# A change to a kernel

A Trainium2 kernel in Tile for eight cores. Each change is traced through the code before it is run; then its result is given, and at the end why.

## The inputs

From the reference program:

~~~python
D_MODEL = 2048
BATCH = 1
SEQ = 256
DEPTH = 2
SB_HEADS = 8
SB_HEAD_DIM = 128
SB_WIDTH = SB_HEADS * SB_HEAD_DIM
QUERY_BLOCK = 128
SSM_WIDTH = D_MODEL // 4
SSM_GROUP = 16
SSM_GROUPS = SSM_WIDTH // SSM_GROUP
SSM_STATE = 64
SCAN_CHUNK = 128
DT_MIN = 1e-3
DT_MAX = 1e-1
MEM_TOKENS = 256
MEM_HEADS = 4
MEM_HEAD_DIM = 128
MEM_WIDTH = MEM_HEADS * MEM_HEAD_DIM
N_BRANCHES = 3
IN_WIDTH = 3 * SB_WIDTH + SSM_WIDTH + MEM_WIDTH + N_BRANCHES * D_MODEL
D_FF = ((8 * D_MODEL + 3 * 256 - 1) // (3 * 256)) * 256
DN_ALPHA = (2 * DEPTH) ** 0.25
DN_BETA = (8 * DEPTH) ** -0.25
LN_EPS = 1e-5
kernel_name = "hybrid_sb_s5_mem_deepnorm"
~~~

The reference program's inputs, by name, type and shape, before any split over the cores:

~~~text
x: bfloat16 [1, 256, 2048]
mem: bfloat16 [1, 256, 2048]
w_in: bfloat16 [2, 2048, 10240]
b_in: bfloat16 [2, 10240]
sb_w_out: bfloat16 [2, 1024, 2048]
ssm_lambda_re: bfloat16 [2, 32, 64]
ssm_lambda_im: bfloat16 [2, 32, 64]
ssm_log_dt: bfloat16 [2, 32]
ssm_b_re: bfloat16 [2, 32, 64, 16]
ssm_b_im: bfloat16 [2, 32, 64, 16]
ssm_c_re: bfloat16 [2, 32, 16, 64]
ssm_c_im: bfloat16 [2, 32, 16, 64]
ssm_d: bfloat16 [2, 512]
ssm_w_glu: bfloat16 [2, 512, 1024]
ssm_w_out: bfloat16 [2, 512, 2048]
mem_w_kv: bfloat16 [2, 2048, 1024]
mem_w_out: bfloat16 [2, 512, 2048]
w_o: bfloat16 [2, 2048, 2048]
ln1_g: bfloat16 [2, 2048]
ln1_b: bfloat16 [2, 2048]
ffn_w_gate_up: bfloat16 [2, 2048, 11264]
ffn_w_down: bfloat16 [2, 5632, 2048]
ln2_g: bfloat16 [2, 2048]
ln2_b: bfloat16 [2, 2048]
~~~

## The kernel

This version passes the check below. Parts that the changes do not touch are left out, as marked.

~~~python
from contextlib import ExitStack
import concourse.bass as bass
import concourse.tile as tile
from concourse import mybir
BF = mybir.dt.bfloat16
F32 = mybir.dt.float32
I32 = mybir.dt.int32
AL = mybir.AluOpType
AF = mybir.ActivationFunctionType
X = mybir.AxisListType.X
ALL = ("core_a", "core_b", "hbm")
GROUPS = [list(range(8))]
D = 2048
ALPHA = 4.0 ** 0.25
EPS = 1e-5
FF = 5632
FFC = 704
TWO_PI = 6.2831845
INV_2PI = 0.15915494309189535
MAGIC = 12582912.0
SCALE = 128.0 ** -0.5
def input_shard_spec():
# ... lines 23 to 38 left out
def kernel(tc, ins, outs):
    nc = tc.nc
    V, S, PE, G, SP = nc.vector, nc.scalar, nc.tensor, nc.gpsimd, nc.sync
# ... lines 42 to 44 left out
    half = pid // 4
    with (
        nc.allow_non_contiguous_dma(reason="small parameter loads"),
        tc.sbuf_pool(name="const", bufs=1) as cp,
        tc.sbuf_pool(name="wts", bufs=1) as wp,
        tc.sbuf_pool(name="act", bufs=1) as ap,
        tc.sbuf_pool(name="tmp", bufs=2) as tp,
        tc.psum_pool(name="acc", bufs=6) as pacc,
        tc.psum_pool(name="ptr", bufs=2) as ptr,
    ):
        ctx = ExitStack()
        EN = mybir.EngineType
        ctx.enter_context(tc.manual_schedule(engines={EN.PE}))
        bulk = []
        DEPTH = 3
        def load1(dst, src):
            i = SP.dma_start(out=dst, in_=src)
            if len(bulk) >= DEPTH:
                tc.add_manual_dep(
                    i.ins, bulk[-DEPTH].ins.name,
                    mybir.DependencyInfo(mybir.DependencyClass.Sync, mybir.DependencyReason.DATA),
                    reason="few loads in flight",
                )
            bulk.append(i)
        def load(dst, src, step=None):
            n = dst.shape[1]
            step = step or n
            for k in range(0, n, step):
                load1(dst[:, k:k + step], src[:, k:k + step])
        def exchange(dst, src, stream, **pattern):
            with tc.collective(replica_groups=GROUPS, shared_outs=[dst], sems=1, stream=stream) as cc:
                inc = cc.remote_dma_broadcast_einops(dst, src, remote_sem=cc.sems[0], **pattern)
                cc.wait_inc(cc.sems[0], inc, acquire=[dst])
        def acc(name="acc"):
            return pacc.tile([128, 512], F32, name=name, tag="acc")
        xnat = ap.tile([128, 4, D], BF, name="xnat", tag="hbuf")
        boot = wp.tile([128, 2, 4096], BF, name="boot", tag="wdn")
# ... lines 82 to 84 left out
        ident = cp.tile([128, 128], BF, name="ident")
# ... lines 86 to 88 left out
        mth = cp.tile([128, 128], F32, name="mth")
# ... lines 90 to 92 left out
        jvi = cp.tile([128, 42], I32, name="jvi")
        G.iota(jvi[:, 0:9], pattern=[[1, 9]], base=0, channel_multiplier=0)
        G.iota(jvi[:, 9:42], pattern=[[1, 33]], base=-1, channel_multiplier=0)
        jv = cp.tile([128, 42], F32, name="jv")
        V.tensor_copy(jv[:], jvi[:])
        same = cp.tile([128, 8, 16], F32, name="same")
# ... lines 99 to 105 left out
        nhalf = cp.tile([128, 1], F32, name="nhalf")
        V.memset(nhalf[:], -0.5)
        ones = cp.tile([128, 1], F32, name="ones")
        V.memset(ones[:], 1.0)
        W = [dict(), dict()]
        def win(l):
            return ins["w_in"][l].rearrange("(k p) e -> p k e", p=128)
        def load_u(l):
            t = W[l]["u"] = wp.tile([128, 16, 64], BF, name="wu", tag="wu")
            load(t[:], win(l)[:, :, bass.ds(pid * 64 + 3072, 64)])
        def load_qkv(l, which):
            if "qkv" not in W[l]:
                W[l]["qkv"] = wp.tile([128, 3, 16, 128], BF, name="wqkv", tag="wqkv")
            for t in which:
                load(W[l]["qkv"][:, t], win(l)[:, :, bass.ds(pid * 128 + 1024 * t, 128)], 8)
        def load_kv(l):
            t = W[l]["kv"] = wp.tile([128, 16, 128], BF, name="wkv", tag="wkv")
            load(t[:], ins["mem_w_kv"][l].rearrange("(p k) e -> p k e", k=16))
        def load_qm(l):
            t = W[l]["qm"] = wp.tile([128, 16, 128], BF, name="wqm", tag="wqm")
            load(t[:], win(l)[:, :, bass.ds(head * 128 + 3584, 128)], 8)
        def load_gate(l, b):
            t = W[l][f"g{b}"] = wp.tile([128, 16, 256], BF, name=f"wg{b}", tag=f"wg{b}")
            load(t[:], win(l)[:, :, bass.ds(pid * 256 + 4096 + 2048 * b, 256)], 4)
        def load_small(l):
            w = W[l]
            blk = ap.tile([128, 40, 256], BF, name="wsmall", tag="hbuf")
            w["glu"] = blk[0:64, 0:8, :]
            glu = ins["ssm_w_glu"][l].rearrange("(r p) e -> p r e", p=64)
            load(blk[0:64, 0:8, 0:128], glu[:, :, bass.ds(head * 128, 128)])
            load(blk[0:64, 0:8, 128:256], glu[:, :, bass.ds(head * 128 + 512, 128)])
            w["sb"] = blk[:, 8:16, :]
            load(w["sb"], ins["sb_w_out"][l].rearrange("(k p) e -> p k e", p=128), 4)
            w["mem"] = blk[:, 20:24, :]
            load(w["mem"], ins["mem_w_out"][l].rearrange("(k p) e -> p k e", p=128))
            w["ssm"] = blk[:, 16:20, :]
            load(w["ssm"], ins["ssm_w_out"][l].rearrange("(k p) e -> p k e", p=128))
            w["o"] = blk[:, 24:40, :].rearrange("p (j n) e -> p j (n e)", j=2)
            for j in range(2):
                for n in range(0, D, 1024):
                    load1(w["o"][:, j, n:n + 1024], ins["w_o"][l][j * 128:j * 128 + 128, n:n + 1024])
        def load_gu(l, blocks):
            src = ins["ffn_w_gate_up"][l].rearrange("(k p) e -> p k e", p=128)
            for b in blocks:
                if b < 2:
                    for i, n in enumerate(("gate", "up")):
                        t = W[l][f"{n}{b}"] = wp.tile([128, 16, 256], BF, name=f"w{n}{b}", tag=("wga", "wg")[b] + str(i))
                        load(t[:], src[:, :, bass.ds(pid * FFC + FF * i + 256 * b, 256)], 4)
                else:
                    t = W[l]["gu2"] = wp.tile([128, 16, 384], BF, name="wgu2", tag="wqkv")
                    for i in range(2):
                        load(t[:, :, 192 * i:192 * i + 192], src[:, :, bass.ds(pid * FFC + FF * i + 512, 192)], 4)
        def load_down(l):
            t = W[l]["down"] = wp.tile([128, 6, D], BF, name="wdown", tag="wdn")
            src = ins["ffn_w_down"][l]
            for i in range(5):
                for n in range(0, D, 1024):
                    load1(t[:, i, n:n + 1024], src[i * 128:i * 128 + 128, n:n + 1024])
            load1(t[0:64, 5, :], src[640:704, :])
        P = [dict(), dict()]
        srow = cp.tile([4, 2 * 128 + 2], BF, name="srow")
        brow = boot[0:4, 1, :].rearrange("p (i c) -> p i c", i=2)
        cn = cp.tile([64, 2, 2, 2, 64], BF, name="cn")
        prow = cp.tile([18, 256], BF, name="prow")
        col = cp.tile([128, 2, 18], F32, name="col")
        lnp = cp.tile([128, 4, 2, 256], BF, name="lnp")
        LN = ("ln1_g", "ln2_g", "ln1_b", "ln2_b")
        def load_ssm_params():
            for i, n in enumerate(("ssm_lambda_re", "ssm_lambda_im")):
                SP.dma_start(out=srow[:, i * 128:i * 128 + 128], in_=ins[n].rearrange("l (q g) p -> (l q) (g p)", q=2))
            SP.dma_start(out=srow[:, 256:258], in_=ins["ssm_log_dt"].rearrange("l (q g) -> (l q) g", q=2))
            for i, n in enumerate(("ssm_b_re", "ssm_b_im")):
                SP.dma_start(out=brow[:, i], in_=ins[n].rearrange("l (q g) p c -> (l q) (g p c)", q=2))
            for i, n in enumerate(("ssm_c_re", "ssm_c_im")):
                SP.dma_start(out=cn[:, i, :, 0, :], in_=ins[n].rearrange("l g c p -> (g c) l p"))
        def load_params():
            b_in = ins["b_in"]
            G.memset(prow[:], 0.0)
            row = lambda r, n: prow[2 * r:2 * r + 2, 0:n]
            G.dma_start(out=row(0, 64), in_=b_in[:, bass.ds(pid * 64 + 3072, 64)])
            G.dma_start(out=row(2, 128), in_=b_in[:, bass.ds(pid * 128 + 1024, 128)])
            G.dma_start(out=row(1, 128), in_=b_in[:, bass.ds(pid * 128, 128)])
            for b in range(3):
                G.dma_start(out=row(4 + b, 256), in_=b_in[:, bass.ds(pid * 256 + 4096 + 2048 * b, 256)])
            G.dma_start(out=row(3, 128), in_=b_in[:, bass.ds(head * 128 + 3584, 128)])
            G.dma_start(out=row(7, 64), in_=ins["ssm_d"][:, :])
            G.dma_start(out=row(8, 128), in_=b_in[:, bass.ds(pid * 128 + 2048, 128)])
        def load_ln():
            for i, n in enumerate(LN):
                for l in range(2):
                    src = ins[n][l].rearrange("(c f) -> c f", c=8).unsqueeze(1).to_broadcast([8, 16, 256])
                    G.dma_start(out=lnp[:, i, l, :], in_=src)
        def prep_params():
            t = ptr.tile([128, 1024], BF, name="prt", tag="tr")
            for j in range(2):
                PE.transpose(t[:, j * 18:j * 18 + 18], prow[:, j * 128:j * 128 + 128], ident[0:18, 0:18])
            V.tensor_copy(col[:].rearrange("p j r -> p (j r)"), t[:, 0:36])
            V.tensor_scalar(col[:, :, 8:14], col[:, :, 8:14], 0.5, None, AL.mult)
            c = lambda r, l, j=0, n=128: col[0:n, j, 2 * r + l:2 * r + l + 1]
            for l in range(2):
                P[l].update(b_u=c(0, l, n=64), b_q=c(1, l), b_k=c(2, l), b_qm=c(3, l), d=c(7, l, n=64), b_v=c(8, l),
                            b_g=[[c(4 + b, l, j) for j in range(2)] for b in range(3)])
        def prep_ln():
            G.tensor_scalar(lnp[:, 0:2], lnp[:, 0:2], 0.5, None, AL.mult)
            for l in range(2):
                for i, n in enumerate(LN):
                    P[l][n] = lnp[:, i, l]
        pw = cp.tile([128, 3, 4, 9], F32, name="pw")
        cs = cp.tile([128, 2, 4, 42], F32, name="cs")
        sinS = cp.tile([128, 2, 4, 33], F32, name="sinS")
        bb = cp.tile([128, 2, 4, 16], F32, name="bb")
        mg = cp.tile([128, 4, 9], F32, name="mg")
        shared = {"pf": "mt2", "wr": "mt1", "turns": "mt0", "tag": "me", "tbg": "gl_th", "tav": "gl_y", "tbv": "gl_y2",
                  "bd": "mt1"}
        f = lambda nm, shape, dt=F32: tp.tile(shape, dt, name=f"sp_{nm}", tag=shared.get(nm, f"sp_{nm}"), bufs=1)
        def prep_scalars():
# ... lines 222 to 224 left out
            t = ptr.tile([128, 1024], BF, name="srt", tag="tr")
            rows = [srow[:, 0:128], srow[:, 128:256], drow[:].rearrange("r g p -> r (g p)"), srow[:, 0:128]]
            rows += [brow[:, i, c::16] for i in range(2) for c in range(16)]
            for n, s in enumerate(rows):
                PE.transpose(t[:, 4 * n:4 * n + 4], s, ident[0:4, 0:4])
            pf = f("pf", [128, 4, 36])
            V.tensor_copy(pf[:].rearrange("p r n -> p n r"), t[:, 0:144].rearrange("p (n r) -> p n r", r=4))
            lre, lim = pf[:, :, 0:1], pf[:, :, 1:2]
            bre, bim = pf[:, :, 4:20], pf[:, :, 20:36]
            dt = f("dt", [128, 4, 1])
            S.activation(dt[:], pf[:, :, 2:3], AF.Exp)
            ar, tr, t8 = f("ar", [128, 4, 1]), f("tr", [128, 4, 1]), f("t8", [128, 4, 1])
            V.tensor_mul(tr[:], lim, dt[:])
            V.tensor_mul(ar[:], lre, dt[:])
            V.tensor_scalar(tr[:], tr[:], INV_2PI, None, AL.mult)
            def wrap(x):
                n = tp.tile([128, 4, 42], F32, name="sp_wr", tag="mt1", bufs=1)
                n = n[:, :, 0:x.shape[2]]
                V.tensor_scalar(n, x, MAGIC, None, AL.add)
                V.tensor_scalar(n, n, MAGIC, None, AL.subtract)
                V.tensor_sub(x, x, n)
# ... lines 246 to 289 left out
        def prep_tables(l):
            p = P[l]
            L = slice(2 * l, 2 * l + 2)
            p["cos"], p["sinS"] = cs[:, 0, L, 9:42], sinS[:, :, L, :]
            decay = cp.tile([128, 2, 2, 17], F32, name="decay", tag="s_decay")
# ... lines 295 to 298 left out
            sw = tp.tile([128, 2, 2, 8, 64], BF, name="sw", tag="part", bufs=1)
# ... lines 300 to 302 left out
            ck = cp.tile([128, 2, 2, 9, 64], BF, name="ck", tag="s_ck")
            G.memset(ck[:], 0.0)
            def cplx(E, nm, dst, n, xr, xi, ar_, ai_, op):
                ta, tb = f("ta" + nm, [128, 2, 9, 16]), f("tb" + nm, [128, 2, 9, 16])
                E.tensor_tensor(ta[:, :, 0:n], xr, ar_, AL.mult)
                E.tensor_tensor(tb[:, :, 0:n], xi, ai_, AL.mult)
                for g in range(2):
                    for q in range(2):
                        c0 = (2 * q + g) * 16
                        E.tensor_tensor(dst[g * 64:g * 64 + 64, q, :, c0:c0 + 16],
                                        ta[g * 64:g * 64 + 64, q, 0:n], tb[g * 64:g * 64 + 64, q, 0:n], op)
# ... lines 314 to 319 left out
            for r in range(2):
                ct = ptr.tile([128, 1024], BF, name="ct", tag="tr")
# ... lines 322 to 337 left out
            wt = cp.tile([128, 16, 128], BF, name="wt", tag="s_wt")
            for hh in range(2):
                tps = ptr.tile([128, 1024], BF, name="wtp", tag="tr")
# ... lines 341 to 354 left out
            kp = cp.tile([128, 4, 64], BF, name="kp", tag="s_kp")
# ... lines 356 to 359 left out
        def XT(xT, k):
            return xT[:, :, (k % 2) * 8 + k // 2, :]
        def transpose_x(h):
            xT = ap.tile([128, 8, 16, 16], BF, name=f"xT{h}", tag=f"xT{h}", bufs=2)
            for j, copy in enumerate((V.tensor_copy, S.copy)):
                t = ptr.tile([128, 1024], BF, name="xt", tag="tr")
                for c in range(8):
                    k = 2 * c + j
                    PE.transpose(t[:, c * 128:(c + 1) * 128], xnat[:, h, k * 128:(k + 1) * 128], ident[:])
                copy(xT[:, :, j * 8:j * 8 + 8, :].rearrange("p r c t -> p c r t"),
                     t[:].rearrange("p (c r t) -> p c r t", c=8, r=8))
            return xT
        def transpose_mem(h):
            for b, copy in enumerate((V.tensor_copy, S.copy)):
                t = ptr.tile([128, 1024], BF, name="xt", tag="tr")
                for i in range(8):
                    PE.transpose(t[:, i * 128:(i + 1) * 128], xnat[:, 2 + h, b * 8 + i::16], ident[:])
                copy(memT[:, b * 8:b * 8 + 8, h * 128:(h + 1) * 128], t[:].rearrange("p (a c) -> p a c", a=8))
        xa = [None, None]
        class MemKV:
            def __init__(s, l):
                s.l = l
            def mm(s):
                ps = acc("kvps")
                for k in range(16):
                    PE.matmul(ps[:, 0:256], W[s.l]["kv"][:, k, :], memT[:, k, :], start=k == 0, stop=k == 15)
                mine = ap.tile([128, 256], BF, name="kvm", tag="kvm")
                S.copy(mine[:], ps[:, 0:256])
                s.every = ap.tile([128, 8, 256], BF, name="kva", tag="sg1")
                exchange(s.every[:], mine[:], "kv", repeat="R p f -> S p R f")
            def sel(s):
                l = s.l
                sel = ap.tile([128, 2, 256], BF, name="kvs", tag="kvs")
                V.tensor_copy(sel[:, 0:1, :], s.every[:, bass.ds(head, 1), :])
                V.tensor_copy(sel[:, 1:2, :], s.every[:, bass.ds(head + 4, 1), :])
                km = cp.tile([128, 256], BF, name=f"km{l}")
                G.tensor_copy(km[:], sel[:, 0, :])
                vm = cp.tile([128, 2, 128], BF, name=f"vm{l}")
                t = ptr.tile([128, 1024], BF, name="vmt", tag="tr")
                for b in range(2):
                    PE.transpose(t[:, b * 128:(b + 1) * 128], sel[:, 1, b * 128:(b + 1) * 128], ident[:])
                S.copy(vm[:].rearrange("p a b -> p (a b)"), t[:, 0:256])
                P[l]["km"], P[l]["vm"] = km, vm
        class Layer:
            def __init__(s, l):
                s.l, s.w, s.p = l, W[l], P[l]
                s.kT = ap.tile([128, 256], BF, name="kT", tag="kT")
                s.vn = ap.tile([128, 2, 128], BF, name="vn", tag="vn")
                s.last = None
        class Mix:
            def __init__(s, L, h, xT):
                s.L, s.l, s.h, s.xT, s.p, s.w = L, L.l, h, xT, L.p, L.w
                s.out = ap.tile([128, 256], BF, name="mixo", tag=f"mixo{h}")
                s.gt = ap.tile([128, 3, 2, 128], BF, name="gt", tag=f"gt{h}")
            def t(s, nm, shape, dt=F32):
                return tp.tile(shape, dt, name=nm, tag=nm, bufs=1)
            def th(s, nm, shape, dt=F32):
                return tp.tile(shape, dt, name=nm, tag=f"{nm}{s.h}", bufs=1)
            def u(s):
                s.u2 = u2 = tp.tile([128, 128], BF, name="u2", tag=f"u2{s.h}", bufs=1)
                ups = acc("ups")
                for k in range(16):
                    PE.matmul(ups[0:64, 0:128], s.w["u"][:, k, :], XT(s.xT, k), start=k == 0, stop=k == 15)
                S.activation(u2[0:64, :], ups[0:64, 0:128], AF.Identity, bias=s.p["b_u"])
                S.activation(u2[64:128, 1:128], ups[0:64, 0:127], AF.Identity, bias=s.p["b_u"])
                V.memset(u2[64:128, 0:128:8], 0.0)
            def sps(s):
                u2, p, h = s.u2, s.p, s.h
                sps = acc("sps")
                for q in range(2):
                    for r in range(2):
                        for kk in range(4):
                            c0 = (r * 2 + q) * 16
                            PE.matmul(sps[:, c0:c0 + 16], p["wt"][:, (q * 2 + r) * 4 + kk, :], u2[:, 7 - 2 * kk::8],
                                      start=kk == 0, stop=kk == 3)
                rot = lambda a, i: a[:, :, 16 * h + i:16 * h + i + 16]
                cosb = lambda i: rot(p["cos"], i).unsqueeze(1).to_broadcast([128, 2, 2, 16])
                sin = lambda r, i: rot(p["sinS"][:, r], i)
                m1, m2 = s.t("ss_m1", [128, 2, 2, 17]), s.t("ss_m2", [128, 2, 2, 16])
                sx = s.t("ss_sx", [128, 2, 2, 16])
                gt = tp.tile([128, 2, 2, 17], F32, name="ss_g", tag="ss_g", bufs=2)
                S.copy(sx[:].rearrange("n r q j -> n (r q j)"), sps[:, 0:64])
                if h == 0:
                    V.memset(m1[:, :, :, 0:1], 0.0)
                else:
                    V.tensor_copy(m1[:, :, :, 0:1], s.L.last[:, :, :, 16:17])
                V.tensor_tensor(m1[:, :, :, 1:17], sx[:], cosb(1), AL.mult)
                for r in range(2):
                    V.tensor_mul(m2[:, r], sx[:, 1 - r], sin(r, 1))
                V.tensor_add(m1[:, :, :, 1:17], m1[:, :, :, 1:17], m2[:])
                fl = lambda t: t[:].rearrange("n r q j -> n (r q j)")
                V.tensor_tensor_scan(fl(gt), fl(p["decay"]), fl(m1), 0.0, AL.mult, AL.add)
                s.L.last = gt
                V.tensor_tensor(sx[:], gt[:, :, :, 0:16], cosb(0), AL.mult)
                for r in range(2):
                    V.tensor_mul(m2[:, r], gt[:, 1 - r, :, 0:16], sin(r, 0))
                s.hp = s.t("ss_hp", [128, 2, 2, 16], BF)
                V.tensor_sub(s.hp[:], sx[:], m2[:])
            def yps(s):
                u2, p, hp = s.u2, s.p, s.hp
                yps = acc("yps")
                yv = yps[0:64, 0:128].rearrange("n (j t) -> n j t", t=8)
                uv = u2[:].rearrange("n (j t) -> n j t", t=8)
                for kk in range(4):
                    k = 2 * kk
                    PE.matmul(yv[:, :, k:8], p["kp"][:, kk, :], uv[:, :, 0:8 - k], start=kk == 0, stop=False)
                for t in range(8):
                    for q in range(2):
                        for r in range(2):
                            PE.matmul(yv[:, :, t], p["ck"][:, q, r, t + 1, :], hp[:, r, q, :], start=False,
                                      stop=t == 7 and q == 1 and r == 1)
                y, y2, th = (s.t(f"gl_{n}", [64, 128]) for n in ("y", "y2", "th"))
                V.scalar_tensor_tensor(y[:], u2[0:64, :], p["d"], yps[0:64, 0:128], AL.mult, AL.add)
                V.tensor_mul(y2[:], y[:], y[:])
                V.tensor_scalar(y2[:], y2[:], 0.044715, 1.0, AL.mult, AL.add)
                V.tensor_mul(y2[:], y2[:], y[:])
                S.activation(th[:], y2[:], AF.Tanh, scale=0.7978845608028654)
                gm = ap.tile([64, 128], BF, name="gm", tag=f"gm{s.h}")
                V.scalar_tensor_tensor(gm[:], th[:], 1.0, y[:], AL.add, AL.mult)
                s.ga = ap.tile([64, 8, 128], BF, name="ga", tag=f"ga{s.h}")
                exchange(s.ga[:], gm[:], f"g{s.h}", repeat="R p f -> S p R f")
            def glu(s):
                w = s.w["glu"]
                gs = s.t("gs", [64, 8, 64], BF)
                V.tensor_copy(gs[:], s.ga[:, :, bass.ds(half * 64, 64)])
                pa, pb = acc("gpa"), acc("gpb")
                for dst, c0 in ((pb, 128), (pa, 0)):
                    for r in range(8):
                        PE.matmul(dst[:, 0:64], w[:, r, c0:c0 + 128], gs[:, r, :], start=r == 0, stop=r == 7)
                th = s.t("gth", [128, 64])
                S.activation(th[:], pb[:, 0:64], AF.Tanh, scale=0.25)
                V.scalar_tensor_tensor(s.out[:, 192:256], th[:], 1.0, pa[:, 0:64], AL.add, AL.mult)
            def send(s):
                s.all = ap.tile([128, 8, 256], BF, name="sg", tag=f"sg{s.h}")
                exchange(s.all[:], s.out[:], f"s{s.h}", repeat="R p f -> S p R f")
            def proj(s, t):
                ps = acc("qk")
                for k in range(16):
                    PE.matmul(ps[:, 0:128], s.w["qkv"][:, t, k, :], XT(s.xT, k), start=k == 0, stop=k == 15)
                return ps[:, 0:128]
            def k(s):
                S.activation(s.L.kT[:, s.h * 128:(s.h + 1) * 128], s.proj(1), AF.Identity, bias=s.p["b_k"])
            def q(s):
                s.qT = s.th("qT", [128, 128], BF)
                S.activation(s.qT[:], s.proj(0), AF.Identity, bias=s.p["b_q"])
            def v(s):
                s.vT = s.th("vT", [128, 128], BF)
                S.activation(s.vT[:], s.proj(2), AF.Identity, bias=s.p["b_v"])
            def vt(s):
                t = ptr.tile([128, 1024], BF, name="vt", tag="tr")
                PE.transpose(t[:, 0:128], s.vT[:], ident[:])
                S.copy(s.L.vn[:, s.h, :], t[:, 0:128])
            def z(s):
                n = 128 * (s.h + 1)
                zp = acc("zp")
                PE.matmul(zp[:, 0:n], s.qT[:], s.L.kT[:, 0:n], start=True, stop=True)
                a, pt = s.th("ath", [128, 256]), s.th("apt", [128, 258])
                S.activation(a[:, 0:n], zp[:, 0:n], AF.Tanh, scale=0.5 * SCALE)
                V.tensor_tensor(a[:, n - 128:n], a[:, n - 128:n], mth[:], AL.min)
                V.tensor_scalar(a[:, 0:n], a[:, 0:n], -0.5, 0.5, AL.mult, AL.add)
                V.memset(pt[:, n:n + 1], 1.0)
                V.tensor_tensor_scan(pt[:, 0:n][:, ::-1], a[:, 0:n][:, ::-1], ones[:].to_broadcast([128, n]), 1.0,
                                     AL.mult, AL.mult)
                s.wb = tp.tile([128, 256], BF, name="awb", tag=f"awb{s.h}", bufs=1)
                V.tensor_sub(s.wb[:, 0:n], pt[:, 1:n + 1], pt[:, 0:n])
            def awt(s):
                n = 128 * (s.h + 1)
                t = ptr.tile([128, 1024], BF, name="awt", tag="tr")
                for b in range(s.h + 1):
                    PE.transpose(t[:, b * 128:(b + 1) * 128], s.wb[:, b * 128:(b + 1) * 128], ident[:])
                s.wT = tp.tile([128, 256], BF, name="awT", tag=f"awT{s.h}", bufs=1)
                S.copy(s.wT[:, 0:n], t[:, 0:n])
            def sbp(s):
                ps = acc("sbp")
                for b in range(s.h + 1):
                    PE.matmul(ps[:, 0:128], s.L.vn[:, b, :], s.wT[:, b * 128:(b + 1) * 128], start=b == 0, stop=b == s.h)
                V.tensor_copy(s.out[:, 0:128], ps[:, 0:128])
            def xs(s):
                s.xsel = s.t("xs", [128, 4, 16, 16], BF)
                V.tensor_copy(s.xsel[:], s.xT[:, bass.ds(half * 4, 4), :, :])
            def qm(s):
                ps = acc("qmp")
                for k in range(16):
                    PE.matmul(ps[:, 0:64], s.w["qm"][:, k, :], XT(s.xsel, k), start=k == 0, stop=k == 15)
                s.qmT = s.th("qm", [128, 64], BF)
                S.activation(s.qmT[:], ps[:, 0:64], AF.Identity, bias=s.p["b_qm"])
            def smp(s):
                sp = acc("smp")
                PE.matmul(sp[0:64, 0:256], s.qmT[:], s.p["km"][:], start=True, stop=True)
                mx = tp.tile([64, 4], F32, name="mx", tag="mx")
                V.reduce_max(mx[:, 0:1], sp[0:64, 0:256], axis=X)
                V.tensor_scalar(mx[:, 1:2], mx[:, 0:1], -SCALE, None, AL.mult)
                e = s.t("me", [64, 256])
                S.activation(e[:], sp[0:64, 0:256], AF.Exp, bias=mx[:, 1:2], scale=SCALE, accum_out=mx[:, 2:3])
                V.reciprocal(mx[:, 3:4], mx[:, 2:3])
                s.pb = s.th("mpb", [64, 256], BF)
                V.tensor_scalar(s.pb[:], e[:], mx[:, 3:4], None, AL.mult)
            def mpt(s):
                t = ptr.tile([128, 1024], BF, name="mpt", tag="tr")
                for b in range(2):
                    PE.transpose(t[:, b * 64:(b + 1) * 64], s.pb[:, b * 128:(b + 1) * 128], ident[0:64, 0:64])
                s.pT = s.th("mpT", [128, 2, 64], BF)
                S.copy(s.pT[:].rearrange("p b t -> p (b t)"), t[:, 0:128])
            def mmp(s):
                ps = acc("mmp")
                for b in range(2):
                    PE.matmul(ps[:, 0:64], s.p["vm"][:, b, :], s.pT[:, b, :], start=b == 0, stop=b == 1)
                V.tensor_copy(s.out[:, 128:192], ps[:, 0:64])
            def g(s, b):
                ps = acc("gps")
                for j in range(2):
                    for k in range(16):
                        PE.matmul(ps[:, j * 128:(j + 1) * 128], s.w[f"g{b}"][:, k, j * 128:(j + 1) * 128], XT(s.xT, k),
                                  start=k == 0, stop=k == 15)
                for j in range(2):
                    S.activation(s.gt[:, b, j, :], ps[:, j * 128:(j + 1) * 128], AF.Tanh, scale=0.5, bias=s.p["b_g"][b][j])
            def br(s):
                w, all_ = s.w, s.all
                ps = [acc(f"br{b}") for b in range(3)]
                for b, wt, kn, rhs in (
                    (0, w["sb"], 8, lambda k: all_[:, k, 0:128]),
                    (2, w["mem"], 4, lambda k: all_[:, k::4, 128:192]),
                    (1, w["ssm"], 4, lambda k: all_[:, k::4, 192:256]),
                ):
                    for j in range(2):
                        for k in range(kn):
                            PE.matmul(ps[b][:, j * 128:(j + 1) * 128], wt[:, k, j * 128:(j + 1) * 128], rhs(k),
                                      start=k == 0, stop=k == kn - 1)
                m = [s.t(f"mt{b}", [128, 256]) for b in range(3)]
                gv = lambda b: s.gt[:, b].rearrange("p j t -> p (j t)")
                for b in (0, 2, 1):
                    V.scalar_tensor_tensor(m[b][:], gv(b), 1.0, ps[b][:, 0:256], AL.add, AL.mult)
                    if b == 2:
                        V.tensor_add(m[0][:], m[0][:], m[2][:])
                s.mm = ap.tile([128, 2, 128], BF, name="mrg", tag=f"mrg{s.h}")
                V.scalar_tensor_tensor(s.mm[:].rearrange("p j t -> p (j t)"), m[1][:], 0.25, m[0][:], AL.mult, AL.add)
            def wo(s):
                return Norm(s.L, 1, s.h).sums(lambda n: [(s.mm[:, j, :], s.w["o"][:, j, n]) for j in range(2)])
        class Norm:
            def __init__(s, L, which, h):
                s.L, s.l, s.n, s.h, s.p = L, L.l, which, h, L.p
            def sums(s, terms):
                part = tp.tile([128, D], BF, name="part", tag="part", bufs=1)
                for n in range(4):
                    c = slice(n * 512, n * 512 + 512)
                    ps = acc("pp")
                    t = terms(c)
                    for i, (a, b) in enumerate(t):
                        PE.matmul(ps[:], a, b, start=i == 0, stop=i == len(t) - 1)
                    (S.copy, V.tensor_copy)[n % 2](part[:, c], ps[:])
                s.recv = ap.tile([128, 8, 256], BF, name="recv", tag="recv")
                exchange(s.recv[:], part[:], f"p{s.h}", rearrange="R (S t) (c f) -> S (c t) R f", sizes={"c": 8})
                return s
            def reduce(s):
                h = s.h
                y = s.y = tp.tile([128, 256], F32, name="ly", tag=f"ly{h}", bufs=1)
                z = s.z = tp.tile([128, 256], F32, name="lz", tag=f"lz{h}", bufs=1)
                st = s.st = tp.tile([128, 2], F32, name="lst", tag=f"lst{h}", bufs=1)
                V.tensor_reduce(z[:], s.recv[:].rearrange("p r f -> p f r"), axis=X, op=AL.add)
                V.scalar_tensor_tensor(y[:], xa[h][:], 2.0 * ALPHA, z[:], AL.mult, AL.add, accum_out=st[:, 0:1])
                S.activation(z[:], y[:], AF.Square, accum_out=st[:, 1:2])
            def stats(s):
                h, st = s.h, s.st
                ps = acc("lps")
                PE.matmul(ps[:, 0:2], same[:].rearrange("p c t -> p (c t)"), st[:], start=True, stop=True)
                m = s.m = tp.tile([128, 8], F32, name="lm", tag=f"lm{h}", bufs=1)
                V.tensor_copy(m[:, 0:2], ps[:, 0:2])
                V.scalar_tensor_tensor(m[:, 2:3], m[:, 0:1], m[:, 0:1], m[:, 1:2], AL.mult, AL.subtract)
                V.tensor_scalar(m[:, 3:4], m[:, 2:3], -0.25, EPS, AL.mult, AL.add)
                G.tensor_tensor(m[:, 4:5], m[:, 3:4], nhalf[:], AL.pow)
            def apply(s):
                m, h, z = s.m, s.h, s.z
                V.tensor_scalar(z[:], s.y[:], m[:, 0:1], m[:, 4:5], AL.subtract, AL.mult)
                V.tensor_mul(z[:], z[:], s.p[f"ln{s.n}_g"])
                xo = ap.tile([128, 256], BF, name="lxo", tag="lxo")
                V.tensor_add(xo[:], z[:], s.p[f"ln{s.n}_b"])
                return xo
            def spread(s):
                xo, h = s.apply(), s.h
                t = ptr.tile([128, 1024], BF, name="lt", tag="tr")
                for j in range(2):
                    PE.transpose(t[:, j * 128:(j + 1) * 128], xo[:, j * 128:(j + 1) * 128], ident[:])
                xs = ap.tile([128, 256], BF, name="lxs", tag="lxs")
                V.tensor_copy(xs[:], t[:, 0:256])
                xT = ap.tile([128, 8, 16, 16], BF, name=f"xT{h}", tag=f"xT{h}", bufs=2)
                exchange(xT[:].rearrange("p r k t -> p r (k t)"), xs[:], f"x{h}", repeat="R p f -> S p R f")
                na = ap.tile([128, 256], F32, name="xa", tag=f"xa{h}", bufs=1)
                G.tensor_tensor(na[:], s.z[:], s.p[f"ln{s.n}_b"], AL.add)
                xa[h] = na
                return xT
            def final(s):
                xo, h = s.apply(), s.h
                xf = ap.tile([128, 8, 256], BF, name=f"xf{h}", tag=f"xT{h}", bufs=2)
                exchange(xf[:], xo[:], f"x{h}", repeat="R p f -> S p R f")
                rows = out[h * 128:(h + 1) * 128, :].rearrange("(r t) (c f) -> c t r f", t=16, c=8)
                for c in range(8):
                    SP.dma_start(out=rows[c], in_=xf[c * 16:c * 16 + 16])
        class Ffn:
            def __init__(s, L, h, xT):
                s.L, s.l, s.w, s.h, s.xT = L, L.l, L.w, h, xT
                s.hm = ap.tile([128, 6, 128], BF, name="hm", tag="hm")
            def mm(s, ps, c, w, col):
                for k in range(16):
                    PE.matmul(ps[:, c:c + 128], w[:, k, col:col + 128], XT(s.xT, k), start=k == 0, stop=k == 15)
            def act(s, dst, pg, pu):
                p, n = pg.shape
                th = tp.tile([128, 256], F32, name="fth", tag="fth")
                S.activation(th[0:p, 0:n], pg, AF.Tanh, scale=0.5)
                V.scalar_tensor_tensor(th[0:p, 0:n], th[0:p, 0:n], 1.0, pg, AL.add, AL.mult)
                V.tensor_mul(dst, th[0:p, 0:n], pu)
            def gate(s, b):
                s.pg = acc("fg")
                for i in range(2):
                    s.mm(s.pg, i * 128, s.w[f"gate{b}"], i * 128)
            def up(s, b):
                pu = acc("fu")
                for i in range(2):
                    s.mm(pu, i * 128, s.w[f"up{b}"], i * 128)
                s.act(s.hm[:, 2 * b:2 * b + 2, :].rearrange("p a b -> p (a b)"), s.pg[:, 0:256], pu[:, 0:256])
            def tail(s):
                w = s.w["gu2"]
                px, pyz = acc("fx"), acc("fyz")
                s.mm(px, 0, w, 0)
                s.mm(pyz, 0, w, 128)
                s.mm(pyz, 128, w, 256)
                u4 = tp.tile([128, 128], F32, name="fu4", tag="fu4", bufs=1)
                u5 = tp.tile([64, 128], F32, name="fu5", tag="fu5", bufs=1)
                S.copy(u4[0:64, :], pyz[64:128, 0:128])
                S.copy(u4[64:128, :], pyz[0:64, 128:256])
                S.copy(u5[:], pyz[64:128, 128:256])
                s.act(s.hm[:, 4, :], px[:, 0:128], u4[:])
                s.act(s.hm[0:64, 5, :], pyz[0:64, 0:128], u5[:])
            def down(s):
                n = [128] * 5 + [64]
                return Norm(s.L, 2, s.h).sums(
                    lambda c: [(s.hm[0:n[i], i, :], s.w["down"][0:n[i], i, c]) for i in range(6)])
        load_ssm_params()
        load_params()
        load_u(0)
        load_gate(0, 0)
        load_qkv(0, (1, 0))
        for h in range(2):
# ... lines 702 to 704 left out
        load_qkv(0, (2,))
        load_qm(0)
        load_gate(0, 1)
        load_gate(0, 2)
        xT = [transpose_x(h) for h in range(2)]
        prep_scalars()
        pt = prep_tables(0)
        next(pt)
        prep_params()
        for h in range(2):
            xa[h] = ap.tile([128, 256], BF, name="xr", tag=f"xa{h}")
            src = ins["x"][0, bass.ds(pid * 16 + 128 * h, 16), :].rearrange("t (c f) -> c t f", c=8)
            for c in range(8):
                G.dma_start(out=xa[h][c * 16:c * 16 + 16], in_=src[c])
        load_ln()
        prep_ln()
        L = Layer(0)
        a, b = [Mix(L, h, xT[h]) for h in range(2)]
        a.u()
        b.u()
        a.g(0)
        b.g(0)
        a.k()
        b.k()
        a.q()
        a.z()
        b.q()
        b.z()
        for _ in pt:
            pass
        transpose_mem(0)
        transpose_mem(1)
        load_small(0)
        a.sps()
        b.sps()
        kv = MemKV(0)
        kv.mm()
        load_kv(1)
        load_gu(0, (0,))
        a.v()
        b.v()
        a.awt()
        a.vt()
        b.vt()
        b.awt()
        a.yps()
        a.xs()
        b.xs()
        a.qm()
        a.sbp()
        b.qm()
        b.sbp()
        b.yps()
        kv.sel()
        a.g(1)
        a.smp()
        b.smp()
        b.g(1)
        load_gu(0, (1, 2))
        a.mpt()
        b.mpt()
        a.g(2)
        a.mmp()
        b.mmp()
        a.glu()
        a.send()
        b.g(2)
        b.glu()
        b.send()
        load_u(1)
        load_qm(1)
        load_gate(1, 2)
        kv = MemKV(1)
        kv.mm()
        load_down(0)
        a.br()
        n0 = a.wo()
        b.br()
        n0.reduce()
        kv.sel()
        n1 = b.wo()
        for l in range(2):
            if l == 0:
                load_small(1)
            if l == 0:
                n0.stats()
            x0 = n0.spread()
            n1.reduce()
            A = Ffn(L, 0, x0)
            A.gate(0)
            n1.stats()
            A.up(0)
            A.gate(1)
            x1 = n1.spread()
            A.up(1)
            A.tail()
            n0 = A.down()
            B = Ffn(L, 1, x1)
            if l == 0:
                pt = prep_tables(1)
                next(pt)
            B.tail()
            if l == 0:
                load_qkv(1, (1, 0, 2))
                next(pt)
            B.gate(1)
            B.up(1)
            if l == 0:
                load_gate(1, 0)
                load_gate(1, 1)
                for _ in pt:
                    pass
            n0.reduce()
            n0.stats()
            B.gate(0)
            if l == 0:
                xT0 = n0.spread()
            else:
                n0.final()
            B.up(0)
            if l == 0:
                load_gu(1, (0,))
            n1 = B.down()
            if l == 1:
                n1.reduce()
                n1.stats()
                n1.final()
                break
            load_down(1)
            L = Layer(1)
            a = Mix(L, 0, xT0)
            a.u()
            a.k()
            a.q()
            a.z()
            a.v()
            a.sps()
            a.xs()
            a.g(2)
            a.vt()
            a.awt()
            a.qm()
            n1.reduce()
            a.sbp()
            a.smp()
            n1.stats()
            a.yps()
            a.g(0)
            a.mpt()
            a.mmp()
            b = Mix(L, 1, n1.spread())
            a.g(1)
            b.u()
            b.k()
            b.q()
            a.glu()
            a.send()
            b.z()
            b.v()
            b.sps()
            b.xs()
            load_gu(1, (2,))
            b.g(2)
            b.vt()
            b.awt()
            b.qm()
            b.sbp()
            b.smp()
            a.br()
            n0 = a.wo()
            b.yps()
            b.g(0)
            b.mpt()
            b.mmp()
            n0.reduce()
            b.g(1)
            load_gu(1, (1,))
            b.glu()
            b.send()
            n0.stats()
            b.br()
            n1 = b.wo()
        ctx.close()
~~~

## The check

Each version is built for the chip and then run in the instruction-level simulator with its race detector on. The run must end, and the outputs must be finite and agree with the reference within bounds. A version can fail by a data race, a semaphore race, a deadlock, NaN or inf, wrong values, a read of memory that it has not written, or a refusal by the build. The simulator fills memory that was never written with NaN and refuses most reads of bytes that still belong to an earlier tile. Tile gives a tile its slot at its first write; tiles of one tag take their slots in the order in which the code first writes them, while other ready work may be reordered; a deadlock over slots is found when the kernel is built.

## Change 1, to the kernel above

~~~diff
--- before.py
+++ after.py
@@ -54,7 +54,7 @@
     ):
         ctx = ExitStack()
         EN = mybir.EngineType
-        ctx.enter_context(tc.manual_schedule(engines={EN.PE}))
+        ctx.enter_context(tc.manual_schedule(engines={EN.PE, EN.DVE, EN.Activation}))
         bulk = []
         DEPTH = 3
         def load1(dst, src):
@@ -215,7 +215,7 @@
         sinS = cp.tile([128, 2, 4, 33], F32, name="sinS")
         bb = cp.tile([128, 2, 4, 16], F32, name="bb")
         mg = cp.tile([128, 4, 9], F32, name="mg")
-        shared = {"pf": "mt2", "wr": "mt1", "turns": "mt0", "tag": "me", "tbg": "gl_th", "tav": "gl_y", "tbv": "gl_y2",
+        shared = {"pf": "mt2", "wr": "mt1", "turns": "mt0", "tag": "me0", "tbg": "me1", "tav": "apt0", "tbv": "apt1",
                   "bd": "mt1"}
         f = lambda nm, shape, dt=F32: tp.tile(shape, dt, name=f"sp_{nm}", tag=shared.get(nm, f"sp_{nm}"), bufs=1)
         def prep_scalars():
@@ -383,9 +383,9 @@
                 ps = acc("kvps")
                 for k in range(16):
                     PE.matmul(ps[:, 0:256], W[s.l]["kv"][:, k, :], memT[:, k, :], start=k == 0, stop=k == 15)
-                mine = ap.tile([128, 256], BF, name="kvm", tag="kvm")
+                mine = ap.tile([128, 256], BF, name="kvm", tag="lxo")
                 S.copy(mine[:], ps[:, 0:256])
-                s.every = ap.tile([128, 8, 256], BF, name="kva", tag="sg1")
+                s.every = ap.tile([128, 8, 256], BF, name="kva", tag="recv")
                 exchange(s.every[:], mine[:], "kv", repeat="R p f -> S p R f")
             def sel(s):
                 l = s.l
@@ -453,7 +453,7 @@
                 V.tensor_tensor(sx[:], gt[:, :, :, 0:16], cosb(0), AL.mult)
                 for r in range(2):
                     V.tensor_mul(m2[:, r], gt[:, 1 - r, :, 0:16], sin(r, 0))
-                s.hp = s.t("ss_hp", [128, 2, 2, 16], BF)
+                s.hp = s.th("ss_hp", [128, 2, 2, 16], BF)
                 V.tensor_sub(s.hp[:], sx[:], m2[:])
             def yps(s):
                 u2, p, hp = s.u2, s.p, s.hp
@@ -468,12 +468,16 @@
                         for r in range(2):
                             PE.matmul(yv[:, :, t], p["ck"][:, q, r, t + 1, :], hp[:, r, q, :], start=False,
                                       stop=t == 7 and q == 1 and r == 1)
-                y, y2, th = (s.t(f"gl_{n}", [64, 128]) for n in ("y", "y2", "th"))
+                y, th = (s.th(f"gl_{n}", [64, 128]) for n in ("y", "th"))
+                y2 = s.t("gl_y2", [64, 128])
                 V.scalar_tensor_tensor(y[:], u2[0:64, :], p["d"], yps[0:64, 0:128], AL.mult, AL.add)
                 V.tensor_mul(y2[:], y[:], y[:])
                 V.tensor_scalar(y2[:], y2[:], 0.044715, 1.0, AL.mult, AL.add)
                 V.tensor_mul(y2[:], y2[:], y[:])
                 S.activation(th[:], y2[:], AF.Tanh, scale=0.7978845608028654)
+                s.y, s.gth = y, th
+            def gelu(s):
+                y, th = s.y, s.gth
                 gm = ap.tile([64, 128], BF, name="gm", tag=f"gm{s.h}")
                 V.scalar_tensor_tensor(gm[:], th[:], 1.0, y[:], AL.add, AL.mult)
                 s.ga = ap.tile([64, 8, 128], BF, name="ga", tag=f"ga{s.h}")
@@ -509,12 +513,15 @@
                 t = ptr.tile([128, 1024], BF, name="vt", tag="tr")
                 PE.transpose(t[:, 0:128], s.vT[:], ident[:])
                 S.copy(s.L.vn[:, s.h, :], t[:, 0:128])
-            def z(s):
+            def zmm(s):
                 n = 128 * (s.h + 1)
                 zp = acc("zp")
                 PE.matmul(zp[:, 0:n], s.qT[:], s.L.kT[:, 0:n], start=True, stop=True)
-                a, pt = s.th("ath", [128, 256]), s.th("apt", [128, 258])
+                s.a = a = s.th("ath", [128, 256])
                 S.activation(a[:, 0:n], zp[:, 0:n], AF.Tanh, scale=0.5 * SCALE)
+            def zd(s):
+                n = 128 * (s.h + 1)
+                a, pt = s.a, s.th("apt", [128, 258])
                 V.tensor_tensor(a[:, n - 128:n], a[:, n - 128:n], mth[:], AL.min)
                 V.tensor_scalar(a[:, 0:n], a[:, 0:n], -0.5, 0.5, AL.mult, AL.add)
                 V.memset(pt[:, n:n + 1], 1.0)
@@ -546,11 +553,13 @@
             def smp(s):
                 sp = acc("smp")
                 PE.matmul(sp[0:64, 0:256], s.qmT[:], s.p["km"][:], start=True, stop=True)
-                mx = tp.tile([64, 4], F32, name="mx", tag="mx")
+                s.mx = mx = tp.tile([64, 4], F32, name="mx", tag="mx")
                 V.reduce_max(mx[:, 0:1], sp[0:64, 0:256], axis=X)
                 V.tensor_scalar(mx[:, 1:2], mx[:, 0:1], -SCALE, None, AL.mult)
-                e = s.t("me", [64, 256])
+                s.e = e = s.th("me", [64, 256])
                 S.activation(e[:], sp[0:64, 0:256], AF.Exp, bias=mx[:, 1:2], scale=SCALE, accum_out=mx[:, 2:3])
+            def soft(s):
+                mx, e = s.mx, s.e
                 V.reciprocal(mx[:, 3:4], mx[:, 2:3])
                 s.pb = s.th("mpb", [64, 256], BF)
                 V.tensor_scalar(s.pb[:], e[:], mx[:, 3:4], None, AL.mult)
@@ -598,6 +607,8 @@
         class Norm:
             def __init__(s, L, which, h):
                 s.L, s.l, s.n, s.h, s.p = L, L.l, which, h, L.p
+                s.xo = None
+                s.scatter = L.l == 0 or which == 1
             def sums(s, terms):
                 part = tp.tile([128, D], BF, name="part", tag="part", bufs=1)
                 for n in range(4):
@@ -607,16 +618,29 @@
                     for i, (a, b) in enumerate(t):
                         PE.matmul(ps[:], a, b, start=i == 0, stop=i == len(t) - 1)
                     (S.copy, V.tensor_copy)[n % 2](part[:, c], ps[:])
-                s.recv = ap.tile([128, 8, 256], BF, name="recv", tag="recv")
-                exchange(s.recv[:], part[:], f"p{s.h}", rearrange="R (S t) (c f) -> S (c t) R f", sizes={"c": 8})
+                if s.scatter:
+                    s.recv = ap.tile([128, 256], BF, name="rsum", tag="rsum")
+                    dst, src = s.recv[:], part[:]
+                    with tc.collective(replica_groups=GROUPS, shared_outs=[dst], shared_ins=[src], sems=1,
+                                       stream=f"p{s.h}") as cc:
+                        inc = cc.remote_dma_broadcast_einops(
+                            dst, src, remote_sem=cc.sems[0], reduce="R (S t) (c f) -> S (c t) f", op=AL.add, sizes={"c": 8})
+                        cc.wait_inc(cc.sems[0], inc, acquire=[dst], acquire_for_writing=[src])
+                else:
+                    s.recv = ap.tile([128, 8, 256], BF, name="recv", tag="recv")
+                    exchange(s.recv[:], part[:], f"p{s.h}", rearrange="R (S t) (c f) -> S (c t) R f", sizes={"c": 8})
                 return s
             def reduce(s):
                 h = s.h
                 y = s.y = tp.tile([128, 256], F32, name="ly", tag=f"ly{h}", bufs=1)
                 z = s.z = tp.tile([128, 256], F32, name="lz", tag=f"lz{h}", bufs=1)
                 st = s.st = tp.tile([128, 2], F32, name="lst", tag=f"lst{h}", bufs=1)
-                V.tensor_reduce(z[:], s.recv[:].rearrange("p r f -> p f r"), axis=X, op=AL.add)
-                V.scalar_tensor_tensor(y[:], xa[h][:], 2.0 * ALPHA, z[:], AL.mult, AL.add, accum_out=st[:, 0:1])
+                total = s.recv
+                if not s.scatter:
+                    total = acc("tot")
+                    for r in range(8):
+                        PE.matmul(total[:, 0:256], ident[:], s.recv[:, r, :], start=r == 0, stop=r == 7)
+                V.scalar_tensor_tensor(y[:], xa[h][:], 2.0 * ALPHA, total[:, 0:256], AL.mult, AL.add, accum_out=st[:, 0:1])
                 S.activation(z[:], y[:], AF.Square, accum_out=st[:, 1:2])
             def stats(s):
                 h, st = s.h, s.st
@@ -629,10 +653,13 @@
                 G.tensor_tensor(m[:, 4:5], m[:, 3:4], nhalf[:], AL.pow)
             def apply(s):
                 m, h, z = s.m, s.h, s.z
+                if s.xo is not None:
+                    return s.xo
                 V.tensor_scalar(z[:], s.y[:], m[:, 0:1], m[:, 4:5], AL.subtract, AL.mult)
                 V.tensor_mul(z[:], z[:], s.p[f"ln{s.n}_g"])
                 xo = ap.tile([128, 256], BF, name="lxo", tag="lxo")
                 V.tensor_add(xo[:], z[:], s.p[f"ln{s.n}_b"])
+                s.xo = xo
                 return xo
             def spread(s):
                 xo, h = s.apply(), s.h
@@ -710,7 +737,6 @@
         prep_scalars()
         pt = prep_tables(0)
         next(pt)
-        prep_params()
         for h in range(2):
             xa[h] = ap.tile([128, 256], BF, name="xr", tag=f"xa{h}")
             src = ins["x"][0, bass.ds(pid * 16 + 128 * h, 16), :].rearrange("t (c f) -> c t f", c=8)
@@ -720,84 +746,93 @@
         prep_ln()
         L = Layer(0)
         a, b = [Mix(L, h, xT[h]) for h in range(2)]
+        prep_params()
         a.u()
         b.u()
         a.g(0)
         b.g(0)
+        next(pt)
         a.k()
         b.k()
+        next(pt)
         a.q()
-        a.z()
+        a.zmm()
         b.q()
-        b.z()
+        b.zmm()
         for _ in pt:
             pass
+        a.sps()
         transpose_mem(0)
+        b.sps()
+        a.zd()
         transpose_mem(1)
         load_small(0)
-        a.sps()
-        b.sps()
         kv = MemKV(0)
         kv.mm()
         load_kv(1)
         load_gu(0, (0,))
-        a.v()
-        b.v()
-        a.awt()
-        a.vt()
-        b.vt()
-        b.awt()
+        b.zd()
         a.yps()
         a.xs()
+        a.v()
+        a.vt()
+        b.yps()
+        a.gelu()
+        b.v()
+        b.vt()
+        a.awt()
+        b.gelu()
+        a.qm()
         b.xs()
-        a.qm()
+        b.awt()
         a.sbp()
+        b.sbp()
         b.qm()
-        b.sbp()
-        b.yps()
+        a.g(1)
         kv.sel()
-        a.g(1)
         a.smp()
         b.smp()
         b.g(1)
         load_gu(0, (1, 2))
+        a.soft()
         a.mpt()
-        b.mpt()
+        b.soft()
         a.g(2)
         a.mmp()
+        b.mpt()
         b.mmp()
         a.glu()
         a.send()
-        b.g(2)
         b.glu()
         b.send()
-        load_u(1)
-        load_qm(1)
-        load_gate(1, 2)
         kv = MemKV(1)
         kv.mm()
         load_down(0)
+        load_u(1)
+        load_qm(1)
         a.br()
         n0 = a.wo()
+        b.g(2)
+        load_gate(1, 2)
+        kv.sel()
         b.br()
         n0.reduce()
-        kv.sel()
+        n0.stats()
+        n0.apply()
         n1 = b.wo()
         for l in range(2):
             if l == 0:
                 load_small(1)
-            if l == 0:
-                n0.stats()
             x0 = n0.spread()
-            n1.reduce()
             A = Ffn(L, 0, x0)
             A.gate(0)
-            n1.stats()
             A.up(0)
             A.gate(1)
+            n1.reduce()
+            A.up(1)
+            n1.stats()
+            A.tail()
             x1 = n1.spread()
-            A.up(1)
-            A.tail()
             n0 = A.down()
             B = Ffn(L, 1, x1)
             if l == 0:
@@ -808,14 +843,13 @@
                 load_qkv(1, (1, 0, 2))
                 next(pt)
             B.gate(1)
+            n0.reduce()
             B.up(1)
+            n0.stats()
             if l == 0:
                 load_gate(1, 0)
                 load_gate(1, 1)
-                for _ in pt:
-                    pass
-            n0.reduce()
-            n0.stats()
+            n0.apply()
             B.gate(0)
             if l == 0:
                 xT0 = n0.spread()
@@ -824,6 +858,8 @@
             B.up(0)
             if l == 0:
                 load_gu(1, (0,))
+                for _ in pt:
+                    pass
             n1 = B.down()
             if l == 1:
                 n1.reduce()
@@ -833,55 +869,63 @@
             load_down(1)
             L = Layer(1)
             a = Mix(L, 0, xT0)
+            a.xs()
             a.u()
             a.k()
             a.q()
-            a.z()
+            a.sps()
+            a.zmm()
             a.v()
-            a.sps()
-            a.xs()
-            a.g(2)
-            a.vt()
-            a.awt()
             a.qm()
             n1.reduce()
+            a.zd()
+            a.g(2)
+            a.yps()
+            n1.stats()
+            a.smp()
+            a.vt()
+            a.g(0)
+            a.gelu()
+            a.soft()
+            n1.apply()
+            a.awt()
+            b = Mix(L, 1, n1.spread())
             a.sbp()
-            a.smp()
-            n1.stats()
-            a.yps()
-            a.g(0)
             a.mpt()
             a.mmp()
-            b = Mix(L, 1, n1.spread())
             a.g(1)
+            a.glu()
+            a.send()
+            b.xs()
             b.u()
             b.k()
             b.q()
-            a.glu()
-            a.send()
-            b.z()
+            b.sps()
+            a.br()
+            b.zmm()
             b.v()
-            b.sps()
-            b.xs()
+            b.zd()
+            b.yps()
+            b.qm()
+            n0 = a.wo()
+            b.gelu()
+            b.smp()
+            b.vt()
             load_gu(1, (2,))
             b.g(2)
-            b.vt()
+            b.soft()
             b.awt()
-            b.qm()
             b.sbp()
-            b.smp()
-            a.br()
-            n0 = a.wo()
-            b.yps()
-            b.g(0)
             b.mpt()
             b.mmp()
+            b.glu()
+            b.send()
+            b.g(0)
             n0.reduce()
+            n0.stats()
             b.g(1)
             load_gu(1, (1,))
-            b.glu()
-            b.send()
-            n0.stats()
+            n0.apply()
             b.br()
             n1 = b.wo()
         ctx.close()
~~~

### Trace

1. Hunks in order.
- `manual_schedule` adds DVE and Activation.
- `shared` moves four prep temporaries to tags `me0`, `me1`, `apt0`, `apt1`.
- `MemKV.mm`: `mine` goes to tag `lxo`, `every` to tag `recv`.
- `ss_hp` becomes per half.
- `yps` splits off `gelu`, with `gl_y` and `gl_th` per half.
- `z` splits into `zmm` and `zd`; `smp` splits off `soft`, with `me` per half.
- `Norm`: `sums` gains a reducing collective into tag `rsum`; `reduce` drops `tensor_reduce` and uses the sum or identity matmuls in PSUM; `apply` caches `xo`.
- The main sequence is reordered, loads included, and `prep_tables` is advanced at other points.

2. Manual order on PE, DVE and ACT. Could three fixed queues form a cycle? All follow one code order, so a cycle needs an instruction that waits for something later in the code: a value not yet produced, or a slot whose last reader is later. Steps 3 to 8 look for these.

3. Prep tags. "tav" and "tbv" now live in `apt0` and `apt1`, "tag" and "tbg" in `me0` and `me1`. Is a Mix tile of those tags first written before the tables finish? In layer 0, `a.zmm()` allocates only `ath`; `apt` is allocated in `zd`, after `for _ in pt: pass`. `me` comes in `smp`, later still. For layer 1 the tables run inside the l=0 loop, after every layer-0 Mix call, and drain before `Layer(1)`. Sizes: [2,9,16] F32 is 1152 bytes against 1024 and 1032; a tag takes its maximum. These lifetimes do not overlap. `sw` shares `part`: `A.down` precedes `prep_tables(1)`, and the moved drain still stands before `B.down()`.

4. `next(pt)` count. Layer 0 now calls it three times before draining; the old code showed at most two calls, in layer 1. Is there a third yield? The yields sit in the left-out parts of `prep_tables`, so this cannot be settled and does not count as a fault.

5. Per-half Mix tiles and names. New attributes `s.y`, `s.gth`, `s.a`, `s.e`, `s.mx` hide no method of Mix; `s.th` stays a method because `th` in `yps` is local. `gl_y2` has one slot, and its last reader, the Tanh of `a.yps`, precedes `b.yps`. `mx` has two slots; in layer 0 `a.smp`, `b.smp`, `a.soft`, `b.soft` hold exactly two. `xs` has one slot: `a.qm` precedes `b.xs` in both layers. `ss_hp0` and `ss_hp1` are separate, so `b.sps` before `a.yps` does not clobber or block.

6. Producers before consumers.
- Layer 0: both `k` calls before `b.zmm`; tables drained before `a.sps`; `a.zd` before `a.awt`, `b.zd` before `b.awt`; `b.vt` before `b.sbp`; `kv.sel` before `a.smp`; each `soft` before its `mpt`; each `gelu` before its `glu`.
- `b.g(2)` moved past `a.wo()` yet precedes `b.br()`.
- Layer 1: `a.xs`, `a.qm`, `a.smp`, `a.soft`, `a.mpt`, `a.mmp`, `a.glu`, `a.send`, `a.br` stand in that order, with `a.sbp` ahead of the send. For b, `b.gelu` precedes `b.glu`, and g(2), g(0), g(1) all precede `b.br`.
- `prep_params()` moved, but it precedes `a.u()`, the first printed reader of `b_u`.

Nothing reads an unset name.

7. Weight slots. `load_gate(1, 2)` reuses `wg2`: its last layer-0 reader is now the late `b.g(2)`, and the load moved directly behind it. `load_gu(0, (1, 2))` takes `wg0`, `wg1` and `wqkv` after `b.g(1)` and `b.v()`. In layer 1, `load_gu(1, (2,))` follows `b.v()`, and `load_gu(1, (1,))` follows both `b.g(0)` and `b.g(1)`. `load_u(1)` and `load_qm(1)` follow `b.u` and `b.qm`. `load_small(1)` follows `b.wo()`. With at most three loads in flight, none waits on a later one.

8. Exchange slots.
- `lxo`, one slot: kv0 `mine`, kv1 `mine`, then n0's `xo`. The cached `xo` must live until `spread`. Between `n0.apply()` and the next `n0.spread()` stand `b.wo()` and `load_small(1)`, neither of which writes `lxo`. In the l=0 tail only `B.gate(0)` intervenes; in layer 1 only `a.awt()` lies between n1's calls. At l=1, `final` consumes it before n1 writes another.
- `recv`: kv1's `every` is live across `a.wo()`, but layer 0 has `s.scatter` true and writes `rsum`, so no clash. At l=1, `n0.reduce()` precedes `B.down()`, so the two FFN tiles do not overlap.
- Each reader precedes the next writer.

9. The reducing collective. Does a peer still read `part` when the next `sums` overwrites it? The source is declared in `shared_ins=[src]`, and the wait carries `acquire_for_writing=[src]`, so the next writer of `part` is ordered behind the wait. `acquire=[dst]` orders the `reduce` read. The Trainium skill's DMA page has an inline CCE unit that adds streams, so an add in flight exists on the chip; it warns that an accumulate beside another access of the same bytes loses data. Whether the helper adds all eight sources before one write or accumulates into `dst` is not printed. Nothing printed contradicts it: [128, 2048] maps with c=8 and t=16 to 128 rows of 256 per core, which matches `rsum`.

Values: the sum is now rounded to bf16 before the F32 residual add. The eight inputs were bf16 already, so one more rounding is of the same size, if the adds are wide.

10. `reduce`. In scatter form the second tensor is bf16 SBUF starting at partition 0, as is `xa`; the vector page's different-quadrant rule is not met. In the other form one operand is PSUM, which keeps to the PSUM page's limit of one PSUM tensor input. `total` is an F32 bank with start at r=0 and stop at r=7, a single group. `z` loses its old first write, but `S.activation(z[:], y[:], AF.Square` writes all of it, and `apply` rewrites it before the multiply; no stale read.

11. PSUM slots. `acc` has six. `pg` lives from `gate` to `up`; at l=1 `tot` falls between, giving two, and `fu` makes three. `br` holds three, whose DVE readers stand in the same call. `ptr` tiles of printed methods are copied out in the same call. Two slots suffice.

12. Space. `gl_*` shrink as prep temporaries leave; `me`, `gl_y`, `gl_th`, `ss_hp` double; `kvm` goes and `rsum` comes. Growth is well under 1 KiB, and the total cannot be formed from the printed lines.

13. Weighing. No printed slot or value points backwards, so a deadlock under the fixed orders is not found. The riskiest new access is the peers' read of `part` in the reducing collective, closed by `acquire_for_writing=[src]`. What remains open is that helper's inner order and the third `next(pt)`. The forecast is a pass.

Verdict before the run: it passes the check (chance of passing: 75 in 100).

### Result

The version passed the check.

## Why change 1 passed

A near version deadlocked:

~~~text
concourse.bass_interp.DeadlockException: Deadlock detected!
Tile xs_948 (needed by I-949, InstTensorCopy from kernel.py::546) is waiting for a slot of tag 'xs' (without tag= or offset=, a tile's tag is its name) of pool 'tmp' (bufs=1); all of that tag's slots are held by xs_924.
Tile kva_1336 (needed by I-1337, InstRemoteDMABroadcastHostgenTriggerAnt from kernel.py::75) is waiting for a slot of tag 'recv' of pool 'act' (bufs=1); all of that tag's slots are held by kva_854.
Tile wup1_1186 (needed by I-1187, InstDMACopy from kernel.py::61) is waiting for a slot of tag 'wg1' of pool 'wts' (bufs=1); all of that tag's slots are held by wg1_239.
[cut]
~~~

From that version to this one:

~~~diff
--- before.py
+++ after.py
@@ -777,5 +777,4 @@
         a.v()
         a.vt()
-        b.xs()
         b.yps()
         a.gelu()
@@ -785,8 +784,9 @@
         b.gelu()
         a.qm()
-        b.qm()
+        b.xs()
         b.awt()
         a.sbp()
         b.sbp()
+        b.qm()
         a.g(1)
         kv.sel()
~~~

The easiest break is the `xs` slot. `s.xsel = s.t("xs", ...)` has `bufs=1` and no half in its tag, so `b.xs()` cannot write until the `a.qm()` matmuls have read a's copy. Here `a.qm()` stands before `b.xs()`, so the awaited reader is earlier in the code on every fixed queue.

The near version had `b.xs()` before `b.yps()`, ahead of `a.qm()`. Its message names tile `xs_948`, needed by an `InstTensorCopy`, waiting for the slot held by `xs_924`. The message gives that pair; the rest of the ring follows from the code and is likely:
- DVE stops at the `b.xs` copy, so `y2` of `b.yps` is not made.
- ACT stops at the Tanh of `b.yps`, ahead of the `b.v` activation that writes `vT`.
- PE stops at the `b.vt` transpose of `vT`, ahead of `a.qm`.

The waits on `recv` and `wg1` are likely downstream: `kv.sel()` and `b.g(1)` come later.

The rule comes from the code and the message: a one-slot tag needs its old reader scheduled, and `EN.DVE, EN.Activation` are now in code order. The original kernel also wrote `b.xs()` before `a.qm()`; there `a.qm()` came next and no PE work before it needed anything that DVE does after `b.xs()`, so the wait could end; DVE was not in fixed order either.

On a chip. No chip run of this version is shown, and a pass in the simulator leaves that open.

The trace in hindsight. Step 2 set the deciding test, a wait on something later in the code, and step 5 applied it: "`a.qm` precedes `b.xs` in both layers". The near version lacked that relation in layer 0, with `b.yps()`, `b.v()` and `b.vt()` between `b.xs()` and `a.qm()`. Step 13 ranked the reads of `part` above it, though the near run shows the `xs` order to be a proven break.

Recounted: the prep temporaries are 1152 bytes against 1024 and 1032, and the tag changes add 576 bytes with each slot padded to 32, with `kvm` and `rsum` at 512 each cancelling.

Step 4 rested on left-out yields; the pass settles that three `next(pt)` calls are accepted. Step 9 left the helper's adding order open; the pass settles its values in the simulator only.

To carry over. When DVE and ACT are put into code order beside PE, check for each one-slot tag that the last reader of the old tile stands before the next tile's first write; otherwise follow what that blocked write holds up on the other fixed queues.
